# A change to a kernel

A Trainium2 kernel in raw Bass. Each change is traced through the code before it is run; then its result is given, and at the end why.

## The inputs

From the reference program:

~~~python
D_MODEL = 1024
BATCH = 1
SEQ = 512
DEPTH = 2
DEC_BATCH = 8
DEC_SEQ = 4
PAST_LEN = 2048
PAGE_SIZE = 128
N_MIXERS = 2
N_LRU_LAYERS = (DEPTH + 1) // 2
N_SWA_LAYERS = DEPTH // 2
D_RNN = D_MODEL
LRU_BLOCKS = 8
LRU_BLOCK = D_RNN // LRU_BLOCKS
CONV_W = 4
LRU_C = 8.0
N_HEADS = 16
HEAD_DIM = 64
N_KV_HEADS = 2
GROUP = N_HEADS // N_KV_HEADS
WINDOW = 128
BLK = WINDOW
QKV_DIM = (N_HEADS + 2 * N_KV_HEADS) * HEAD_DIM
D_FF = 4 * D_MODEL
ALPHA = (2.0 * DEPTH) ** 0.25
BETA = (8.0 * DEPTH) ** -0.25
LN_EPS = 1e-5
kernel_name = 'hybrid_rglru_swa_sink_decoder_step'
~~~

The reference program's inputs, by name, type and shape:

~~~text
x_prompt: float32 [1, 512, 1024]
x_sample: float32 [8, 4, 1024]
state_lru_h: float32 [1, 8, 1024]
state_lru_conv: float32 [1, 8, 3, 1024]
cache_swa_k: float32 [1, 8, 128, 2, 64]
cache_swa_v: float32 [1, 8, 128, 2, 64]
lru_w_x: float32 [1, 1024, 1024]
lru_b_x: float32 [1, 1024]
lru_w_y: float32 [1, 1024, 1024]
lru_b_y: float32 [1, 1024]
lru_conv_w: float32 [1, 4, 1024]
lru_conv_b: float32 [1, 1024]
lru_w_ga: float32 [1, 8, 128, 128]
lru_b_ga: float32 [1, 8, 128]
lru_w_gi: float32 [1, 8, 128, 128]
lru_b_gi: float32 [1, 8, 128]
lru_lam: float32 [1, 1024]
lru_w_out: float32 [1, 1024, 1024]
lru_b_out: float32 [1, 1024]
swa_w_qkv: float32 [1, 1024, 1280]
swa_b_qkv: float32 [1, 1280]
swa_sinks: float32 [1, 16]
swa_w_o: float32 [1, 1024, 1024]
swa_b_o: float32 [1, 1024]
mlp_w_up: float32 [2, 1024, 4096]
mlp_w_down: float32 [2, 4096, 1024]
ln1_g: float32 [2, 1024]
ln1_b: float32 [2, 1024]
ln2_g: float32 [2, 1024]
ln2_b: float32 [2, 1024]
~~~

## The kernel

This version passes the check below. Parts that the changes do not touch are left out, as marked.

~~~python
import numpy as np
import concourse.bass as bass
from concourse import mybir
from contextlib import ExitStack
F32 = mybir.dt.float32
F32R = mybir.dt.float32r
ALU = mybir.AluOpType
ACT = mybir.ActivationFunctionType
AX = mybir.AxisListType
D = 1024
SEQ, DEC_B, DEC_T = 512, 8, 4
NS = DEC_B * DEC_T
TOK = SEQ + NS
KT = D // 128
DFF = 4 * D
CHUNKS = DFF // 512
WIN = 128
NB = SEQ // WIN
NKV, GRP, HD = 2, 8, 64
# ... lines 20 to 22 left out
NEG = -1.0e30
HALF = [(0, 256), (256, TOK - 256)]
HW = TOK - 256
VEC = {}
# ... lines 27 to 33 left out
NVEC = _at
def step_width(T):
# ... lines 36 to 41 stand in the diff
def build(nc, xp_t, xs_t, vec, w_y, w_x, w_ga, w_gi, w_out, w_qkv, w_o, w_up, w_down,
          ck_t, cache_k, cache_v, y_t, small, k_p, v_p, k_s, v_s):
    ctx = ExitStack()
    with ctx:
        top = [nc.sbuf_base]
        def place(name, shape, dt, at=None):
            size = int(np.prod(shape[1:])) * 4
            if at is None:
                at = (top[0] + 31) // 32 * 32
                top[0] = at + size
            t = nc.alloc_sbuf_tensor_at(name, shape, dt, offset=at)
            t_at[name] = at
            return t
        t_at = {}
# ... lines 56 to 58 left out
        x_hi = place("x_hi", [128, KT, TOK], F32R)
        x_lo = place("x_lo", [128, KT, TOK], F32R)
        m_hi = place("m_hi", [128, KT, TOK], F32R)
        m_lo = place("m_lo", [128, KT, TOK], F32R)
        acc = place("acc", [128, KT, TOK], F32)
# ... lines 64 to 68 left out
        top[0] = t_at["gate_hi"] + 8 * HW * 4 + 4096
        ones = place("ones", [128, 128], F32)
# ... lines 71 to 77 stand in the diff
        xc_at = place("xc_even", [128, 2, HW], F32)
        th_g = place("th_g", [128, 2, HW], F32)
# ... lines 80 to 84 left out
        sqt = place("sqt", [128, 2, HW], F32, t_at["sq"])
# ... lines 86 to 110 left out
        v_t = place("v_t", [128, TOK], F32, t_at["m_lo"] + m_half)
        k_t = place("k_t", [128, TOK], F32, t_at["m_lo"] + m_half + 4 * TOK)
        v_tok = place("v_tok", [128, NB, 128], F32, t_at["m_lo"] + m_half + 8 * TOK)
        k_tok = place("k_tok", [128, 128], F32, t_at["m_lo"] + m_half + 8 * TOK + 2048)
# ... lines 115 to 125 stand in the diff
        def sem(name):
            return ctx.enter_context(nc.semaphore(name))
# ... lines 128 to 131 left out
        s_whi, s_wlo = sem("slab_hi_done"), sem("slab_lo_done")
        s_unit = sem("unit_done")
        s_evA, s_evV = sem("read_by_scalar"), sem("read_by_vector")
# ... lines 135 to 144 left out
        s_sqt, s_s1, s_s2 = sem("square_ready"), sem("sum_added"), sem("square_added")
        s_var, s_std = sem("variance_ready"), sem("deviation_ready")
        s_xhat, s_y, s_ylo, s_res = sem("normed"), sem("y_ready"), sem("y_lo_done"), sem("residual_done")
# ... lines 148 to 153 left out
        s_cache = sem("cache_loaded")
        s_tok = sem("token_major_transposed")
        s_tokc = sem("token_major_copied")
        s_sc, s_sm, s_max = sem("scores_done"), sem("scores_masked"), sem("max_ready")
        s_exp, s_den, s_nrm = sem("exp_done"), sem("denominators_ready"), sem("probs_normed")
        s_pt, s_pt_read = sem("probs_transposed"), sem("probs_t_copied")
        s_pv, s_ohi, s_olo = sem("values_done"), sem("mixed_hi"), sem("mixed_lo")
# ... lines 161 to 163 left out
        def psum(l, c, p, t):
            n = chunk_unit(l, c, {P1: 6, P6: 6, P7: 6, P4: 6, P5: 4, P3: 4, P2: 2}[p])
            return bank[:, (n + t) % BANKS, :]
        def V(name, a=0, n=1):
            at = VEC[name][0]
# ... lines 169 to 177 stand in the diff
                plan(("gate", s - 1), "AAAA")
            plan(("y", s), "AA")
# ... lines 180 to 187 stand in the diff
        def plan_mlp(l):
            plan(("ln", 2 * l, 1), "AV")
            plan(("first", l), "A" * 4 + "V" * 8 + "A" * 4 + "V" * 8)
            plan(("loop", l), ("AA-VAAAA-V-V---A" + "V" * 16) * (CHUNKS - 2))
# ... lines 192 to 209 left out
        def unit_of(name, L, h, m):
            if name == "down":
                return down_unit(L // 2, CHUNKS - 1, h, m)
            if h == 0:
                return mark[(name, L, 0)] + m
            return mark[(name, L, 1, 0)] + m if m < ahead(L) else mark[(name, L, 1, 1)] + m - ahead(L)
# ... lines 216 to 225 stand in the diff
            return sum(1 for r in reader[:n] if r == who)
        yv, xv, ov, qv, pv = (w.rearrange("(k p) c -> p k c", p=128) for w in (w_y, w_x, w_out, w_qkv, w_o))
# ... lines 228 to 231 left out
        job_at = {}
# ... lines 233 to 238 left out
        def arrive(k=1):
            st = turn[0] % STAGES
# ... lines 241 to 293 left out
        def frees(name, end, n=4):
            w = job_at[name][1]
            for k in range(n):
                free_at[w + k] = end
        for p in range(4):
            frees(("pair", p), mark[("y", 2 * p + 1)] + 2)
        for l in range(2):
            frees(("o", l, 0), unit_of("o", 2 * l, 1, 3) + 1)
            frees(("o", l, 1), unit_of("o", 2 * l, 1, 7) + 1)
            w0 = job_at[("mlp", l)][1]
            for c in range(CHUNKS):
                for k in range(4):
                    up_done = product_done(l, c, P4) if 0 < c < CHUNKS - 1 else up_unit(l, c, 1, 3) + 1
# ... lines 307 to 327 stand in the diff
                        src.rearrange("p (i q) -> p i q", i=2))
            return (dst[:, :, SEQ:TOK].rearrange("p i (b t) -> p b i t", t=DEC_T),
                    src.rearrange("p (b i t) -> p b i t", b=DEC_B, i=KT))
        @block.sync
        def _(sp):
            def put(st, src):
                n = int(np.prod(src.shape[1:]))
                dst = stage[:, st, 0:n]
                if len(src.shape) == 3:
                    dst = dst.rearrange("p (k c) -> p k c", k=src.shape[1])
                sp.dma_start(dst, src).then_inc(s_arrived[st], 16)
# ... lines 339 to 438 left out
        def _(act):
            A = nc.scalar.activation
            seq = [0]
            def ordered(ins):
                seq[0] += 1
                ins.then_inc(s_seqA, 1)
                return seq[0]
            def split(js):
                for j in js:
                    hi, _, raw = split_targets(j)
                    kind, w = jobs[j]
                    act.wait_ge(s_arrived[where[j][0]], where[j][1])
                    if kind == "w" and w >= SLOTS:
                        act.wait_ge(s_unit, free_at[w - SLOTS])
                    if kind == "g" and j >= 14:
                        act.wait_ge(s_unit, mark[("gate", 2 * ((j - 4) // 5) - 3)] + 4)
                    A(hi, raw, ACT.Copy).then_inc(s_whi, 1)
            def split_in(l, c, k, freed, i=0):
                j = split_no(l, c, k)
                hi, _, raw = split_targets(j)
# ... lines 459 to 462 left out
                act.wait_ge(s_unit, i * 32 + freed)
# ... lines 464 to 470 stand in the diff
                    if h == 0:
                        act.wait_ge(s_xa[k], 16)
                    elif k == 0:
# ... lines 474 to 581 left out
            def square(L, h, m):
                c0, n = HALF[h]
                pos = tile_pos(L, h, m)
# ... lines 585 to 591 stand in the diff
            act.wait_ge(s_evA, read_by(mark[("y", 7)] + 2, "A"))
            A(z[:, 1, :, :HW], z[:, 1, :, :HW], ACT.Gelu_apprx_tanh).then_inc(s_gelu, 1)
            square(0, 0, 2)
            square(0, 0, 3)
            chain_hi(7)
            def norm_stats(L, h):
                _, n = HALF[h]
# ... lines 599 to 605 left out
            def norm_apply(L, h, beside=lambda t: None):
                c0, n = HALF[h]
                idx = 2 * L + h
                for k in range(KT):
# ... lines 610 to 612 left out
                    if L < 3:
                        A(x_hi[:, k, c0:c0 + n], xhat, ACT.Identity, bias=b, scale=g)
                        A(xhat, xhat, ACT.Identity, bias=b, scale=g).then_inc(s_y, 1)
                    elif k % 2 == 0:
                        A(xhat, xhat, ACT.Identity, bias=b, scale=g).then_inc(s_yout[0], 1)
                    if k % 2:
                        beside(k // 2)
            def tiles(L, early, late):
                def beside(t):
# ... lines 622 to 628 stand in the diff
                    square(L, 1, m)
# ... lines 630 to 750 left out
            def qkv(g, h, ts=range(4)):
# ... lines 752 to 758 stand in the diff
                    else:
                        bq = dv[:, 4, i - 2:i - 1]
                        if h == 1:
                            ordered(A(q_s[:, :, i - 2, :], src[:, 256:n].rearrange("p (b t) -> p b t", t=DEC_T),
                                      ACT.Identity, bias=bq, scale=HD ** -0.5))
                        A(q_tile(i - 2)[:, c0:c0 + 256], src[:, 0:256], ACT.Identity, bias=bq, scale=HD ** -0.5)\
                            .then_inc(s_evA, 1)
            qj = [job_at[("qkv", g)][0] for g in range(3)]
            split([qj[1]])
            norm_stats(1, 1)
# ... lines 769 to 815 stand in the diff
            norm_apply(3, 1)
        @block.vector
        def _(dve):
            vt = nc.vector
            seq = [0]
            def ordered(ins):
                seq[0] += 1
                ins.then_inc(s_seqV, 1)
                dve.wait_ge(s_seqV, seq[0])
            def split(js):
                for j in js:
                    hi, lo, raw = split_targets(j)
                    dve.wait_ge(s_whi, j + 1)
                    vt.tensor_tensor(lo, raw, hi.bitcast(F32), ALU.subtract).then_inc(s_wlo, 1)
# ... lines 830 to 861 left out
            def token_sum_3(l, part):
                hi, lo = halves(0)
                if part == 0:
# ... lines 865 to 867 left out
                    vt.tensor_tensor(raw_a[:, :, 0:256], acc[:, 0:4, 256:512], hi, ALU.subtract).then_inc(s_seqV, 1)
                else:
                    dve.wait_ge(s_seqV, seq[0])
                    vt.tensor_tensor(raw_a[:, :, 0:256], raw_a[:, :, 0:256], lo, ALU.subtract).then_inc(s_ssum, 1)
            def token_sum_4(l):
                hi, lo = halves(4)
                dve.wait_ge(s_slo, 4 * l + 2)
                ordered(vt.tensor_tensor(raw_b[:, :, 0:256], hi, raw_b[:, :, 0:256], ALU.subtract))
                vt.tensor_tensor(raw_b[:, :, 0:256], raw_b[:, :, 0:256], lo, ALU.add).then_inc(s_ssum, 1)
            def token_lo(l, n, lo, hi, raw):
                dve.wait_ge(s_shi, 4 * l + n)
# ... lines 879 to 885 stand in the diff
                    dve.wait_ge(s_xhi, 4 * h + k + 1)
                    vt.tensor_tensor(x_lo[:, 2 * k:2 * k + 2, c0:c0 + n], acc[:, 2 * k:2 * k + 2, c0:c0 + n],
                                     x_hi[:, 2 * k:2 * k + 2, c0:c0 + n].bitcast(F32), ALU.subtract).then_inc(s_xlo, 1)
# ... lines 889 to 979 left out
            for s in range(8):
# ... lines 981 to 990 left out
                for k in range(CONV):
                    for t in range(2):
# ... lines 993 to 997 left out
                        else:
                            ins = vt.scalar_tensor_tensor(xp, u[:, t, k:k + 256], wk, xp, ALU.mult, ALU.add)
                        if h == 1:
# ... lines 1001 to 1005 left out
                            else:
                                ins = vt.scalar_tensor_tensor(xs, us[:, t, :, k:k + DEC_T], wk, xs, ALU.mult, ALU.add)
# ... lines 1008 to 1058 left out
            def norm_apply(L, h, after_low=lambda t: None, after_mult=lambda t: None, after_centre=lambda: None,
# ... lines 1060 to 1079 left out
                for t in range(4):
                    vt.tensor_tensor(pair(acc, t), pair(acc, t), wide(rstd), ALU.mult).then_inc(s_xhat, 1)
# ... lines 1082 to 1085 left out
            def add_tile(name, L, h, m):
                n0 = unit_of(name, L, h, m)
                tile_done(L, h, m, unit(n0), read_by(n0 + 1, "V"))
            def tiles(name, L, early, late):
                def beside(t):
# ... lines 1091 to 1097 stand in the diff
                for m in range(ahead(L)):
                    add_tile(name, L, 1, m)
# ... lines 1100 to 1281 left out
            qj = job_at[("qkv", 1)][0]
# ... lines 1283 to 1298 stand in the diff
                else:
                    mk = V("mask_rows", 0, 2 * w).rearrange("p (b c) -> p b c", b=2)
                    for v in range(2):
                        ins = vt.tensor_tensor(pr[:, 2 * v:2 * v + 2, :], src[:, 2 * v:2 * v + 2, :], mk, ALU.add)
                        if v == 0:
                            seq[0] += 1
# ... lines 1305 to 1338 stand in the diff
            norm_apply(3, 1)
        @block.gpsimd
        def _(pool):
            pt = nc.gpsimd
# ... lines 1343 to 1356 left out
            for s in range(8):
# ... lines 1358 to 1363 left out
                if s:
                    pool.wait_ge(s_unit, mark[("gate", s - 1)] + 4)
# ... lines 1366 to 1372 left out
            def add_square(L, h, m):
# ... lines 1374 to 1386 stand in the diff
                for k in range(KT):
                    a = acc[:, k, c0:c0 + n]
                    if L == 1:
                        pool.wait_ge(s_ylo, 8 * 3 + (k + 1 if h else 2))
                        pt.tensor_scalar(a, a, ALPHA, V("b_o", k), ALU.mult, ALU.add).then_inc(s_res, 1)
                    elif k % 2:
                        pool.wait_ge(s_xhat, 4 * idx + k // 2 + 1)
# ... lines 1394 to 1400 stand in the diff
            def mlp(l):
# ... lines 1402 to 1413 left out
            pool.dma_start(kc_t[:, :, :], ck_t).then_inc(s_cache, 16)
            pool.dma_start(vc[:, :, :], cache_v.rearrange("b s c -> s b c")).then_inc(s_cache, 16)
            pool.dma_start(k_s[:, 0:WIN - DEC_T, :], cache_k[:, DEC_T:WIN, :]).then_inc(s_kept, 16)
# ... lines 1417 to 1448 stand in the diff
                    mm(out, wh, xl, start=False, stop=False)
                    ins = mm(out, wl, xh, start=False, stop=(k == last))
                ins.then_inc(s_unit, 1)
# ... lines 1452 to 1457 left out
            def pair_unit(n, w0, t, h):
                free_bank(n)
                product(n, HALF[h][1], [(*slab(w0, k // 4, 256 * (k % 4) + 128 * t), *act_cols(x_hi, x_lo, k, h))
                                        for k in range(KT)])
            def quad_pieces(w0, t, h, hi=x_hi, lo=x_lo):
                return [(*slab(w0, k // 2, 512 * (k % 2) + 128 * t), *act_cols(hi, lo, k, h)) for k in range(KT)]
# ... lines 1464 to 1477 left out
            def norm_sums(L, h):
                _, n = HALF[h]
                n0 = mark[("ln", L, h)]
                pe.wait_ge(s_s1, tile_pos(L, h, 7) + 1)
                free_bank(n0)
                mm(bank[:, n0 % BANKS, :n], ones[:, :], sums[h][0][:, :n], start=True, stop=True).then_inc(s_unit, 1)
                pe.wait_ge(s_s2, tile_pos(L, h, 7) + 1)
                free_bank(n0 + 1)
                mm(bank[:, (n0 + 1) % BANKS, :n], ones[:, :], sums[h][1][:, :n], start=True, stop=True)\
                    .then_inc(s_unit, 1)
# ... lines 1488 to 1504 left out
            def group_by_half(n0, h, pieces_of, ready, middle=None, early=3):
                width = HALF[h][1]
                for t in range(4):
# ... lines 1508 to 1514 stand in the diff
                    if k == KT - 1:
                        ins.then_inc(s_unit, 1)
                for k in range(4):
                    for on in ready(k):
                        pe.wait_ge(*on)
                    for t in range(4):
                        step(t, k)
                    if middle and k == early:
                        middle()
                for t in range(4):
                    for k in range(4, KT):
                        if t == 0:
                            for on in ready(k):
                                pe.wait_ge(*on)
                        step(t, k)
# ... lines 1530 to 1567 left out
            def first_tiles(n0, j, pieces_of):
                def step(t, k):
                    one_step(n0, t, k, 0, pieces_of)
                for pair in ((0, 1), (2, 3)):
                    for t in pair:
                        free_bank(n0 + t)
                    for k in range(KT - 2):
                        pe.wait_ge(s_wlo, j + 1 + k // 2)
# ... lines 1576 to 1579 left out
                pe.wait_ge(s_wlo, j + 4)
                pe.wait_ge(s_plo, 7)
# ... lines 1582 to 1591 stand in the diff
                            n0 = unit_of("o", L, 0, m)
                            if m == 0:
                                first_tiles(n0, j, lambda t: quad_pieces(w0, t, 0, *src))
                            if m == 4:
# ... lines 1596 to 1617 stand in the diff
                for m in range(4):
                    down_bank(l, c, h, m, i)
                for k in range(4):
                    pe.wait_ge(s_hlo, i * 8 + (t0 + k + 1))
                    if h == 0 and 0 < c < CHUNKS - 1:
                        pe.wait_ge(s_wlo, i * SPLITS + (split_no(l, c, DOWN[k]) + 1))
                    elif h == 0:
                        pe.wait_ge(s_wlo, slabs_of(l, c) + 5 + k)
# ... lines 1626 to 1708 left out
            def mlp(l):
# ... lines 1710 to 1731 left out
                up(l, last, 1, w0, ts=(0,))
# ... lines 1733 to 1742 stand in the diff
                    w = step_width(T)
                    for v in range(2):
                        for e in range(2):
                            ins = mm(bank[:, b0 + v, 256 * e:256 * e + w],
# ... lines 1747 to 1752 stand in the diff
                                b = 4 * bq + j
                                out = bank[32 * j:32 * j + 32, b0 + v, 256 * bq:256 * bq + WIN + NS]
                                qs = q_s[HD * v:HD * v + HD, b, :, :]
                                mm(out[:, 0:WIN], qs, kc_t[HD * v:HD * v + HD, b, :], start=True, stop=True)
# ... lines 1757 to 1850 stand in the diff
           lru_w_x, lru_b_x, lru_w_y, lru_b_y, lru_conv_w, lru_conv_b,
# ... lines 1852 to 1873 left out
    rows = np.full((128, 2, WIN + NS), NEG, np.float32)
# ... lines 1875 to 1919 left out
~~~

## The check

Each version is built for the chip and then run in the instruction-level simulator with its race detector on. The run must end, and the outputs must be finite and agree with the reference within bounds. A version can fail by a data race, a semaphore race, a deadlock, NaN or inf, wrong values, a read of memory that it has not written, or a refusal by the build. The simulator fills memory that was never written with NaN and refuses most reads of bytes that still belong to an earlier tile.

## Change 1, to the kernel above

~~~diff
--- before.py
+++ after.py
@@ -36,6 +36,8 @@
     return WIN + NS if T == 16 else (WIN if T < 4 else 2 * WIN)
 def tile_pos(L, h, m):
     return 16 * L + 8 * h + m
+TILES = (0, 1, 2, 4, 5, 6, 3, 7, 8, 12, 9, 13, 10, 14, 11, 15, 16)
+PROBS = 3
 STAGES = 4
 SLOTS = 8
 BANKS = 8
@@ -71,7 +73,6 @@
         dv = place("dv", [128, 12, KT], F32)
         tiny = place("tiny", [128, 8, KT], F32)
         out_small = place("out_small", [128, KT, 9 * 4], F32)
-        scratch = (top[0] + 31) // 32 * 32
         z = place("z", [128, 2, 2, HW], F32)
         sq = place("sq", [128, 2, HW], F32)
         th_r = place("th_r", [128, 2, HW], F32)
@@ -115,11 +116,12 @@
         kv_new = place("kv_new", [NS, 2, 128], F32, t_at["m_lo"] + m_half + 8 * TOK + 2560)
         q_a = place("q_a", [128, 4, SEQ], F32, t_at["m_hi"])
         q_b = place("q_b", [128, 4, SEQ], F32, t_at["m_lo"])
-        probs = place("probs", [128, 4, 4, 256], F32, scratch)
+        probs = place("probs", [128, PROBS, 4, 256], F32, t_at["sq"])
+        sqt_late = place("sqt_late", [128, 2, HW], F32, t_at["z"] + 8 * HW)
         probs_t = place("probs_t", [128, 2, 2, 512], F32, t_at["gate_hi"])
         stat = place("stat", [128, 4, 8, 4], F32, t_at["xc_lo"])
         q_s = place("q_s", [128, DEC_B, KT, DEC_T], F32, t_at["xc_hi"])
-        assert scratch + 16384 <= top[0]
+        assert t_at["sq"] + PROBS * 4096 <= t_at["sum_b"]
         def q_tile(i):
             return (q_a if i < 4 else q_b)[:, i % 4, :]
         bank = ctx.enter_context(nc.psum_tensor("bank", [128, BANKS, 512], F32))
@@ -169,9 +171,16 @@
             return vecs[:, at + a:at + a + n]
         reader = []
         mark = {}
-        def plan(name, who):
+        special = {}
+        def plan(name, who, banks=()):
             mark[name] = len(reader)
+            for k, b in enumerate(banks):
+                special[len(reader) + k] = b
             reader.extend(who)
+        def bank_of(n):
+            return special[n] if n in special else n % BANKS
+        def used_before(n):
+            return max(k for k in range(n) if bank_of(k) == bank_of(n))
         for s in range(8):
             plan(("x", s), "AA")
             if s:
@@ -180,8 +189,8 @@
         plan(("gate", 7), "AAAA")
         def ahead(L):
             return 2 if L == 0 else 1
-        def plan_tiles(name, L):
-            plan((name, L, 0), "V" * 8)
+        def plan_tiles(name, L, banks=()):
+            plan((name, L, 0), "V" * 8, banks)
             plan((name, L, 1, 0), "V" * ahead(L))
             plan(("ln", L, 0), "AV")
             plan((name, L, 1, 1), "V" * (8 - ahead(L)))
@@ -216,10 +225,18 @@
         plan_tiles("o", 0)
         plan_mlp(0)
         plan(("ln", 1, 1), "AV")
-        for g, h in ((0, 0), (1, 0), (0, 1), (1, 1), (2, 0), (2, 1)):
-            plan(("qkv", g, h), "AAAA" if g < 2 else "AA")
-        mark["attention"] = len(reader)
-        plan_tiles("o", 2)
+        plan(("qkv", 0, 0), "AAAA")
+        plan(("qkv", 1, 0), "AAAA")
+        ab = [(mark[("qkv", 0, 0)] + k) % BANKS for k in range(BANKS)]
+        PV, FILL, SCORE, TRANS = ab[0], ab[1:4], ab[4:6], ab[6:8]
+        plan(("qkv", 0, 1), "AAAA", ab[0:4])
+        plan(("qkv", 1, 1), "AA", FILL[0:2])
+        plan(("qkv", 2, 0), "AA", (FILL[2], FILL[0]))
+        plan(("qkv", 1, 1, 2), "AA", FILL[0:2])
+        plan(("qkv", 2, 1), "AA", (FILL[2], FILL[0]))
+        def qkv_unit(g, h, t):
+            return mark[("qkv", 1, 1, 2)] + t - 2 if (g, h) == (1, 1) and t >= 2 else mark[("qkv", g, h)] + t
+        plan_tiles("o", 2, [FILL[(m + 1) % 3] for m in range(KT)])
         plan_mlp(1)
         plan(("ln", 3, 1), "AV")
         def read_by(n, who):
@@ -307,21 +324,25 @@
                     free_at[w0 + 8 * c + k] = up_done
                     free_at[w0 + 8 * c + 4 + k] = down_unit(l, c, 1, 7) + 1
         for g, n in enumerate((4, 4, 2)):
-            frees(("qkv", g), mark[("qkv", g, 1)] + n, n)
+            frees(("qkv", g), qkv_unit(g, 1, n - 1) + 1, n)
         def next_jobs(s):
             p, h = s // 2, s % 2
             j = (job_at[("pair", p + 1)] if p < 3 else job_at[("o", 0, 0)])[0]
             return range(j, j + 2) if h == 0 else range(j + 2, j + (5 if p < 3 else 4))
         def next_slabs(name):
             return range(job_at[name][0], job_at[name][0] + 4)
-        def score_bank(T):
-            return (mark["attention"] + 2 * (T % 2)) % BANKS
-        def trans_bank(kb):
-            return (mark["attention"] + 4 + kb) % BANKS
-        def pv_bank(T):
-            return (mark["attention"] + 6 + T % 2) % BANKS
-        def mixed(T, dst):
-            src = bank[:, pv_bank(T), 0:256]
+        def qk_units(T):
+            if T == 16:
+                return qkv_unit(2, 1, 1)
+            h, i = T // 8, 2 * (T % 4) + 3
+            return max(qkv_unit(0, h, 0), qkv_unit(i // 4, h, i % 4))
+        def w_o_slab(o):
+            return job_at[("o", 1, 0)][0] + o - 3 if 3 <= o < 11 else None
+        def mixed_now(o):
+            return () if o < 2 else (o - 1,) if o < 7 else (6, 7) if o == 7 else (o,)
+        def mixed(o, dst):
+            T = TILES[o]
+            src = bank[:, PV, 256 * (o % 2):256 * (o % 2) + 256]
             if T < 16:
                 n, i = T // 4, 2 * (T % 4)
                 return (dst[:, i:i + 2, WIN * n:WIN * n + WIN],
@@ -464,7 +485,7 @@
                 A(hi, raw, ACT.Copy).then_inc(s_whi, 1)
             def unit(n):
                 act.wait_ge(s_unit, n + 1)
-                return bank[:, n % BANKS, :]
+                return bank[:, bank_of(n), :]
             def x_split(h, ks=range(4)):
                 c0, n = HALF[h]
                 for k in ks:
@@ -585,7 +606,7 @@
                 act.wait_ge(s_evV, read_by(unit_of("down" if L % 2 else "o", L, h, m) + 1, "V"))
                 if pos >= 2:
                     act.wait_ge(s_s2, pos - 1)
-                A(sqt[:, pos % 2, :n], acc[:, m, c0:c0 + n], ACT.Square).then_inc(s_sqt, 1)
+                A((sqt_late if L == 2 else sqt)[:, pos % 2, :n], acc[:, m, c0:c0 + n], ACT.Square).then_inc(s_sqt, 1)
             square(0, 0, 0)
             square(0, 0, 1)
             chain_root(7, last)
@@ -622,7 +643,7 @@
                     if t:
                         square(L, 1, 2 + t)
                         split(late[t - 1:t])
-                for m in range(4 if L == 0 else 0, KT):
+                for m in range(4 if L == 0 else KT, KT):
                     split(early[m:m + 1])
                     square(L, 0, m)
                 for m in range(ahead(L)):
@@ -752,7 +773,7 @@
                 c0, n = HALF[h]
                 for t in ts:
                     i = 4 * g + t
-                    src = unit(mark[("qkv", g, h)] + t)[:, :n]
+                    src = unit(qkv_unit(g, h, t))[:, :n]
                     if i < 2:
                         A((k_t if i == 0 else v_t)[:, c0:c0 + n], src, ACT.Identity, bias=V("b_qkv", i))\
                             .then_inc(s_evA, 1)
@@ -769,47 +790,61 @@
             split(range(qj[1] + 1, qj[1] + 4))
             qkv(0, 0)
             norm_apply(1, 1, lambda t: qkv(1, 0, [t]))
-            qkv(0, 1)
+            def exponentials(o):
+                w = step_width(TILES[o])
+                act.wait_ge(s_max, o + 1)
+                for e in range(4):
+                    pr = probs[:, o % PROBS, e, 0:w]
+                    ordered(A(pr, pr, ACT.Exp, bias=stat[:, o % 4, 1, e:e + 1], accum_out=stat[:, o % 4, 2, e:e + 1]))
+                A(stat[:, o % 4, 4, :], stat[:, o % 4, 3, :], ACT.Exp).then_inc(s_exp, 1)
+            def take_transposes(o):
+                act.wait_ge(s_pt, o + 1)
+                if o >= 2:
+                    act.wait_ge(s_pv, o - 1)
+                ins = A(probs_t[:, o % 2, 0, :], bank[:, TRANS[0], :], ACT.Copy)
+                if step_width(TILES[o]) > WIN:
+                    ordered(ins)
+                    rows = NS if TILES[o] == 16 else 128
+                    ins = A(probs_t[0:rows, o % 2, 1, :], bank[0:rows, TRANS[1], :], ACT.Copy)
+                ins.then_inc(s_pt_read, 1)
+            def take_mixed(o):
+                act.wait_ge(s_pv, o + 1)
+                dst, src = mixed(o, x_hi)
+                A(dst, src, ACT.Copy).then_inc(s_ohi, 1)
+            qkv(0, 1, [0])
+            exponentials(0)
+            qkv(0, 1, [1, 2, 3])
             split([qj[2], qj[2] + 1])
-            qkv(1, 1)
+            exponentials(1)
+            qkv(1, 1, [0])
+            exponentials(2)
+            qkv(1, 1, [1])
+            take_transposes(0)
+            qkv(2, 0, [0])
+            take_transposes(1)
+            exponentials(3)
             act.wait_ge(s_tok, 1)
-            A(v_tok[:, :, :], bank[:, score_bank(1), :].rearrange("p (n d) -> p n d", n=NB), ACT.Copy)\
+            A(v_tok[:, :, :], bank[:, FILL[1], :].rearrange("p (n d) -> p n d", n=NB), ACT.Copy).then_inc(s_tokc, 1)
+            act.wait_ge(s_tok, 2)
+            A(k_tok[:, :], bank[:, FILL[2], 0:128], ACT.Copy).then_inc(s_tokc, 1)
+            A(kv_new[:, :, :], bank[0:NS, FILL[2], 128:384].rearrange("p (n d) -> p n d", n=2), ACT.Copy)\
                 .then_inc(s_tokc, 1)
-            act.wait_ge(s_tok, 2)
-            A(k_tok[:, :], bank[:, score_bank(1) + 1, 0:128], ACT.Copy).then_inc(s_tokc, 1)
-            A(kv_new[:, :, :], bank[0:NS, score_bank(1) + 1, 128:384].rearrange("p (n d) -> p n d", n=2), ACT.Copy)\
-                .then_inc(s_tokc, 1)
-            oj = job_at[("o", 1, 0)][0]
-            def exponentials(T):
-                w = step_width(T)
-                act.wait_ge(s_max, T + 1)
-                for e in range(4):
-                    pr = probs[:, T % 4, e, 0:w]
-                    ordered(A(pr, pr, ACT.Exp, bias=stat[:, T % 4, 1, e:e + 1], accum_out=stat[:, T % 4, 2, e:e + 1]))
-                A(stat[:, T % 4, 4, :], stat[:, T % 4, 3, :], ACT.Exp).then_inc(s_exp, 1)
-            exponentials(0)
-            qkv(2, 0, range(2))
-            qkv(2, 1, range(2))
-            exponentials(1)
-            for it in range(17 + 2):
-                if it + 2 < 17:
-                    exponentials(it + 2)
-                if it < 17:
-                    act.wait_ge(s_pt, it + 1)
-                    if it >= 2:
-                        act.wait_ge(s_pv, it - 1)
-                    ins = A(probs_t[:, it % 2, 0, :], bank[:, trans_bank(0), :], ACT.Copy)
-                    if step_width(it) > WIN:
-                        ordered(ins)
-                        rows = NS if it == 16 else 128
-                        ins = A(probs_t[0:rows, it % 2, 1, :], bank[0:rows, trans_bank(1), :], ACT.Copy)
-                    ins.then_inc(s_pt_read, 1)
-                if it >= 2:
-                    act.wait_ge(s_pv, it - 1)
-                    dst, src = mixed(it - 2, x_hi)
-                    A(dst, src, ACT.Copy).then_inc(s_ohi, 1)
-                if it % 2 == 0 and it < 16:
-                    split([oj + it // 2])
+            qkv(2, 0, [1])
+            take_mixed(0)
+            for o in range(2, 17):
+                take_transposes(o)
+                if w_o_slab(o) is not None:
+                    split([w_o_slab(o)])
+                if o + 2 < 17:
+                    exponentials(o + 2)
+                if o in (2, 3):
+                    qkv(1, 1, [o])
+                elif o in (5, 6):
+                    qkv(2, 1, [o - 5])
+                for v in mixed_now(o):
+                    take_mixed(v)
+                if 8 <= o < 16:
+                    square(2, 0, o - 8)
             tiles(2, (), next_slabs(("mlp", 1)))
             mlp(1)
             norm_stats(3, 1)
@@ -879,7 +914,7 @@
                 vt.tensor_tensor(lo, raw, hi.bitcast(F32), ALU.subtract).then_inc(s_slo, 1)
             def unit(n):
                 dve.wait_ge(s_unit, n + 1)
-                return bank[:, n % BANKS, :]
+                return bank[:, bank_of(n), :]
             def x_split(h, ks=range(4)):
                 c0, n = HALF[h]
                 for k in ks:
@@ -1091,7 +1126,7 @@
                     add_tile(name, L, 1, 3 + t)
                     if t:
                         split(late[t - 1:t])
-                for m in range(4 if L == 0 else 0, KT):
+                for m in range(4 if L == 0 else KT, KT):
                     add_tile(name, L, 0, m)
                     if m % 2:
                         split(early[m // 2:m // 2 + 1])
@@ -1283,16 +1318,15 @@
             split([qj])
             norm_stats(1, 1)
             norm_apply(1, 1, after_centre=lambda: split([qj + 1, qj + 2]), after_root=lambda: split([qj + 3]))
-            split(range(qj + 4, qj + 6))
-            oj = job_at[("o", 1, 0)][0]
-            def mask_max(T):
+            def mask_max(o):
+                T = TILES[o]
                 w = step_width(T)
-                st = stat[:, T % 4]
-                dve.wait_ge(s_sc, T + 1)
-                if T >= 4:
-                    dve.wait_ge(s_pt, T - 3)
-                pr = probs[:, T % 4, :, 0:w]
-                src = bank[:, score_bank(T):score_bank(T) + 2, :].rearrange("p v (i c) -> p (v i) c", i=2)[:, :, 0:w]
+                st = stat[:, o % 4]
+                dve.wait_ge(s_sc, o + 1)
+                if o >= PROBS:
+                    dve.wait_ge(s_pt, o - PROBS + 1)
+                pr = probs[:, o % PROBS, :, 0:w]
+                src = bank[:, SCORE[0]:SCORE[0] + 2, :].rearrange("p v (i c) -> p (v i) c", i=2)[:, :, 0:w]
                 if T < 16:
                     mk = V("mask", 2 * WIN - w, w).rearrange("p (o c) -> p o c", o=1).broadcast_to([128, 4, w])
                     vt.tensor_tensor(pr, src, mk, ALU.add).then_inc(s_sm, 1)
@@ -1305,34 +1339,45 @@
                             ins.then_inc(s_seqV, 1)
                     ins.then_inc(s_sm, 1)
                 sink = V("sinks", 4 * (T % 4), 4) if T < 16 else V("sink_rows", 0, 4)
-                dve.wait_ge(s_sm, T + 1)
+                dve.wait_ge(s_sm, o + 1)
                 ordered(vt.tensor_reduce(st[:, 0, :], pr, AX.X, ALU.max))
                 ordered(vt.tensor_tensor(st[:, 0, :], st[:, 0, :], sink, ALU.max))
                 seq[0] += 1
                 vt.tensor_tensor(st[:, 3, :], sink, st[:, 0, :], ALU.subtract).then_inc(s_seqV, 1)
                 vt.tensor_scalar(st[:, 1, :], st[:, 0, :], -1.0, None, ALU.mult).then_inc(s_max, 1)
-            def denominators(T):
-                st = stat[:, T % 4]
-                dve.wait_ge(s_exp, T + 1)
+            def denominators(o):
+                st = stat[:, o % 4]
+                dve.wait_ge(s_exp, o + 1)
                 ordered(vt.tensor_tensor(st[:, 5, :], st[:, 2, :], st[:, 4, :], ALU.add))
                 vt.reciprocal(st[:, 6, :], st[:, 5, :]).then_inc(s_den, 1)
+            def mixed_lo(o):
+                dve.wait_ge(s_ohi, o + 1)
+                dst, src = mixed(o, x_lo)
+                hi, _ = mixed(o, x_hi)
+                vt.tensor_tensor(dst, src, hi.bitcast(F32), ALU.subtract).then_inc(s_olo, 1)
             mask_max(0)
             mask_max(1)
             denominators(0)
+            split(range(qj + 4, qj + 6))
             mask_max(2)
             denominators(1)
-            for it in range(17 + 2):
-                if it + 3 < 17:
-                    mask_max(it + 3)
-                if it + 2 < 17:
-                    denominators(it + 2)
-                if it >= 2:
-                    dve.wait_ge(s_ohi, it - 1)
-                    dst, src = mixed(it - 2, x_lo)
-                    hi, _ = mixed(it - 2, x_hi)
-                    vt.tensor_tensor(dst, src, hi.bitcast(F32), ALU.subtract).then_inc(s_olo, 1)
-            dve.wait_ge(s_wlo, oj + 8)
-            dve.wait_ge(s_res, 16)
+            mask_max(3)
+            denominators(2)
+            mask_max(4)
+            denominators(3)
+            mixed_lo(0)
+            for o in range(2, 17):
+                if o + 3 < 17:
+                    mask_max(o + 3)
+                if o == 8:
+                    dve.wait_ge(s_res, 16)
+                if 8 <= o < 16:
+                    add_tile("o", 2, 0, o - 8)
+                for v in mixed_now(o):
+                    mixed_lo(v)
+                if o + 2 < 17:
+                    denominators(o + 2)
+            dve.wait_ge(s_wlo, job_at[("o", 1, 0)][0] + 8)
             tiles("o", 2, (), next_slabs(("mlp", 1)))
             mlp(1)
             norm_stats(3, 1)
@@ -1374,13 +1419,14 @@
                 _, n = HALF[h]
                 pos = tile_pos(L, h, m)
                 s2 = sums[h][1]
+                squares = sqt_late if L == 2 else sqt
                 pool.wait_ge(s_sqt, pos + 1)
                 if pos:
                     pool.wait_ge(s_s2, pos)
                 if m == 0:
-                    pt.tensor_copy(s2[:, :n], sqt[:, pos % 2, :n]).then_inc(s_s2, 1)
+                    pt.tensor_copy(s2[:, :n], squares[:, pos % 2, :n]).then_inc(s_s2, 1)
                 else:
-                    pt.tensor_tensor(s2[:, :n], sqt[:, pos % 2, :n], s2[:, :n], ALU.add).then_inc(s_s2, 1)
+                    pt.tensor_tensor(s2[:, :n], squares[:, pos % 2, :n], s2[:, :n], ALU.add).then_inc(s_s2, 1)
             def residual(L, h):
                 c0, n = HALF[h]
                 idx = 2 * L + h
@@ -1394,7 +1440,7 @@
                         pt.tensor_scalar(a, a, V("ln_g", L * KT + k), V("ln_b", L * KT + k), ALU.mult, ALU.add)\
                           .then_inc(s_yout[1], 1)
             def tiles(L):
-                for pos in range(2 * KT):
+                for pos in range(KT if L else 0, 2 * KT):
                     if (L, pos) == (0, 4):
                         low_product(7)
                     add_square(L, pos // KT, pos % KT)
@@ -1417,32 +1463,37 @@
             pool.dma_start(v_s[:, 0:WIN - DEC_T, :], cache_v[:, DEC_T:WIN, :]).then_inc(s_kept, 16)
             pool.dma_start(small, out_small[:, :, :]).then_inc(s_kept, 16)
             mlp(0)
-            oj = job_at[("o", 1, 0)][0]
-            for T in range(17):
-                w = step_width(T)
-                pool.wait_ge(s_den, T + 1)
+            def normalise(o):
+                w = step_width(TILES[o])
+                pool.wait_ge(s_den, o + 1)
                 for e in range(4):
-                    pr = probs[:, T % 4, e, 0:w]
-                    pt.tensor_scalar(pr, pr, stat[:, T % 4, 6, e:e + 1], 1.0, ALU.mult, ALU.mult).then_inc(s_nrm, 1)
-                if T in (1, 3, 5, 7, 9, 11, 13, 16):
-                    j = oj + T // 2 - T // 16
+                    pr = probs[:, o % PROBS, e, 0:w]
+                    pt.tensor_scalar(pr, pr, stat[:, o % 4, 6, e:e + 1], 1.0, ALU.mult, ALU.mult).then_inc(s_nrm, 1)
+            for o in range(4):
+                normalise(o)
+            for o in range(2, 17):
+                j = w_o_slab(o)
+                if j is not None:
                     hi, lo, raw = split_targets(j)
                     pool.wait_ge(s_whi, j + 1)
                     pool.wait_ge(s_wlo, j)
                     pt.tensor_tensor(lo, raw, hi.bitcast(F32), ALU.subtract).then_inc(s_wlo, 1)
+                if 8 <= o - 1 < 16:
+                    add_square(2, 0, o - 9)
+                if o + 2 < 17:
+                    normalise(o + 2)
             tiles(2)
             mlp(1)
         @block.tensor
         def _(pe):
             mm = nc.tensor.matmul
             def free_bank(n):
-                prev = n - BANKS
-                if prev >= floor[0]:
+                if n >= BANKS:
+                    prev = used_before(n)
                     who = reader[prev]
                     pe.wait_ge(s_evA if who == "A" else s_evV, read_by(prev + 1, who))
-            floor = [0]
             def product(n, width, pieces):
-                out = bank[:, n % BANKS, :width]
+                out = bank[:, bank_of(n), :width]
                 last = len(pieces) - 1
                 for k, (wh, wl, xh, xl) in enumerate(pieces):
                     mm(out, wh, xh, start=(k == 0), stop=False)
@@ -1508,7 +1559,7 @@
                     free_bank(n0 + t)
                 def step(t, k):
                     wh, wl, xh, xl = pieces_of(t)[k]
-                    out = bank[:, (n0 + t) % BANKS, :width]
+                    out = bank[:, bank_of(n0 + t), :width]
                     mm(out, wh, xh, start=(k == 0), stop=False)
                     mm(out, wh, xl, start=False, stop=False)
                     ins = mm(out, wl, xh, start=False, stop=(k == KT - 1))
@@ -1582,10 +1633,17 @@
                 for t in range(4):
                     for k in range(KT - 2, KT):
                         step(t, k)
-            def project(l, between={}):
+            def late_tile(m):
+                j, w0 = job_at[("o", 1, m // 4)]
+                n0 = unit_of("o", 2, 0, m)
+                pe.wait_ge(s_wlo, j + 4)
+                pe.wait_ge(s_olo, 8)
+                free_bank(n0)
+                product(n0, HALF[0][1], quad_pieces(w0, m % 4, 0))
+            def project(l):
                 L = 2 * l
                 src = (m_hi, m_lo) if l == 0 else (x_hi, x_lo)
-                for h in range(2):
+                for h in range(l, 2):
                     for m in range(KT):
                         j, w0 = job_at[("o", l, m // 4)]
                         if l == 0 and h == 0:
@@ -1596,22 +1654,20 @@
                                 group_by_half(n0, 0, lambda t: quad_pieces(w0, t, 0, *src),
                                               lambda k: ((s_wlo, j + 1 + k // 2),))
                             continue
-                        if h == 0 and m % 4 == 0:
-                            pe.wait_ge(s_wlo, j + 4)
                         if (h, m) == (1, ahead(L)):
                             norm_sums(L, 0)
                         if l == 0 and m < 2 and h == 1:
                             if m == 0:
                                 two_tiles(unit_of("o", L, 1, 0), lambda t: quad_pieces(w0, t, 1, *src))
                             continue
-                        if l == 1 and h == 0 and m in (0, 4, 6):
-                            pe.wait_ge(*((s_sm, 17) if m == 0 else (s_pt_read, 17) if m == 4 else (s_olo, 17)))
+                        if l == 1 and m == 0:
+                            pe.wait_ge(s_sm, 17)
+                            pe.wait_ge(s_pt_read, 17)
+                            pe.wait_ge(s_olo, 17)
                         n0 = unit_of("o", L, h, m)
                         free_bank(n0)
                         pieces = quad_pieces(w0, m % 4, h, *src)
                         product(n0, HALF[h][1], pieces)
-                        if h == 0 and m in between:
-                            between[m]()
             def down(l, c, h, w0, i=0):
                 t0 = (CHUNKS * l + c) * 8 + 4 * h + 2
                 width = HALF[h][1]
@@ -1733,10 +1789,11 @@
                 norm_sums(2 * l + 1, 0)
                 up(l, last, 1, w0, ts=(1, 2, 3))
                 down(l, last, 1, w0)
-            def scores(T):
-                b0 = score_bank(T)
-                if T >= 2:
-                    pe.wait_ge(s_sm, T - 1)
+            def scores(o):
+                T, b0 = TILES[o], SCORE[0]
+                if o:
+                    pe.wait_ge(s_sm, o)
+                pe.wait_ge(s_evA, read_by(qk_units(T) + 1, "A"))
                 if T < 16:
                     n = T // 4
                     lo = 0 if n == 0 else WIN * (n - 1)
@@ -1747,6 +1804,7 @@
                                      q_tile(2 * (T % 4) + e)[HD * v:HD * v + HD, WIN * n:WIN * n + WIN],
                                      k_t[HD * v:HD * v + HD, lo:lo + w], start=True, stop=True)
                 else:
+                    pe.wait_ge(s_cache, 32)
                     for v in range(2):
                         for bq in range(2):
                             for j in range(4):
@@ -1757,94 +1815,96 @@
                                 ins = mm(out[:, WIN:WIN + NS], qs, k_t[HD * v:HD * v + HD, SEQ:TOK],
                                          start=True, stop=True)
                 ins.then_inc(s_sc, 1)
-            def transposes(T):
-                w = step_width(T)
-                pe.wait_ge(s_nrm, 4 * T + 4)
-                if T:
-                    pe.wait_ge(s_pt_read, T)
+            def transposes(o):
+                w = step_width(TILES[o])
+                pe.wait_ge(s_nrm, 4 * o + 4)
+                if o:
+                    pe.wait_ge(s_pt_read, o)
                 for kb in range(2 if w > WIN else 1):
                     wk = min(WIN, w - WIN * kb)
                     for e in range(4):
-                        ins = nc.tensor.transpose(bank[0:wk, trans_bank(kb), 128 * e:128 * e + 128],
-                                                  probs[:, T % 4, e, WIN * kb:WIN * kb + wk], ident)
+                        ins = nc.tensor.transpose(bank[0:wk, TRANS[kb], 128 * e:128 * e + 128],
+                                                  probs[:, o % PROBS, e, WIN * kb:WIN * kb + wk], ident)
                 ins.then_inc(s_pt, 1)
-            def values(T):
-                pe.wait_ge(s_pt_read, T + 1)
-                if T >= 2:
-                    pe.wait_ge(s_olo, T - 1)
+            def values(o):
+                T = TILES[o]
+                pe.wait_ge(s_pt_read, o + 1)
+                if o >= 2:
+                    pe.wait_ge(s_olo, o - 1)
+                else:
+                    pe.wait_ge(s_tokc, 3)
                 for v in range(2):
-                    out = bank[HD * v:HD * v + HD, pv_bank(T), 0:256]
+                    out = bank[HD * v:HD * v + HD, PV, 256 * (o % 2):256 * (o % 2) + 256]
                     if T < 16:
                         n = T // 4
                         blocks = [n] if n == 0 else [n - 1, n]
                         for kb, blk in enumerate(blocks):
                             ins = mm(out, v_tok[:, blk, HD * v:HD * v + HD],
-                                     probs_t[:, T % 2, kb, 256 * v:256 * v + 256],
+                                     probs_t[:, o % 2, kb, 256 * v:256 * v + 256],
                                      start=(kb == 0), stop=(kb == len(blocks) - 1))
                     else:
                         for b in range(DEC_B):
                             at = 128 * (2 * v + b // 4) + 32 * (b % 4)
                             mm(out[:, 32 * b:32 * b + 32], vc[:, b, HD * v:HD * v + HD],
-                               probs_t[:, T % 2, 0, at:at + 32], start=True, stop=False)
+                               probs_t[:, o % 2, 0, at:at + 32], start=True, stop=False)
                             ins = mm(out[:, 32 * b:32 * b + 32], kv_new[:, 1, HD * v:HD * v + HD],
-                                     probs_t[0:NS, T % 2, 1, at:at + 32], start=False, stop=True)
+                                     probs_t[0:NS, o % 2, 1, at:at + 32], start=False, stop=True)
                 ins.then_inc(s_pv, 1)
             project(0)
             mlp(0)
-            def qkv(g, h, only=None):
+            def qkv_group(g, h, middle=None):
                 j, w0 = job_at[("qkv", g)]
-                nu = 4 if g < 2 else 2
-                n0 = mark[("qkv", g, h)]
-                if h == 0 and g == 1:
-                    group_by_half(n0, h, lambda t: quad_pieces(w0, t, h), lambda k: ((s_wlo, j + k // 2 + 1),))
+                group_by_half(qkv_unit(g, h, 0), h, lambda t: quad_pieces(w0, t, h),
+                              lambda k: ((s_wlo, j + k // 2 + 1), (s_ylo, 8 * (2 + h) + k + 1)), middle)
+            def qkv(g, h, t):
+                j, w0 = job_at[("qkv", g)]
+                n0 = qkv_unit(g, h, t)
+                if g == 2:
+                    pe.wait_ge(s_wlo, j + 2)
+                    pair_unit(n0, w0, t, h)
                     return
-                if h == 0 and g == 2 and not only:
-                    pe.wait_ge(s_wlo, j + nu)
-                if g == 0:
-                    group_by_half(n0, h, lambda t: quad_pieces(w0, t, h),
-                                  lambda k: ((s_wlo, j + k // 2 + 1), (s_ylo, 8 * (2 + h) + k + 1)),
-                                  (lambda: norm_sums(1, 1)) if h == 0 else None)
-                    return
-                if g == 2:
-                    pair_unit(n0 + only, w0, only, h)
-                    return
-                for t in range(nu):
-                    free_bank(n0 + t)
-                    product(n0 + t, HALF[h][1], quad_pieces(w0, t, h))
-            for g, h in ((0, 0), (1, 0), (0, 1), (1, 1)):
-                qkv(g, h)
+                free_bank(n0)
+                product(n0, HALF[h][1], quad_pieces(w0, t, h))
             ident = V("ident", 0, 128)
-            tb = score_bank(1)
+            qkv_group(0, 0, lambda: norm_sums(1, 1))
+            qkv_group(1, 0)
+            qkv_group(0, 1, lambda: scores(0))
+            scores(1)
+            qkv(1, 1, 0)
+            scores(2)
+            qkv(1, 1, 1)
+            pe.wait_ge(s_evA, read_by(qkv_unit(1, 0, 3) + 1, "A"))
+            transposes(0)
+            scores(3)
             qkv(2, 0, 0)
-            pe.wait_ge(s_evA, read_by(mark[("qkv", 2, 0)], "A"))
-            pe.wait_ge(s_evV, read_by(mark[("qkv", 2, 0)], "V"))
-            scores(0)
+            transposes(1)
+            scores(4)
+            pe.wait_ge(s_evA, read_by(qkv_unit(2, 0, 0) + 1, "A"))
             for n in range(NB):
-                ins = nc.tensor.transpose(bank[:, tb, 128 * n:128 * n + 128], v_t[:, 128 * n:128 * n + 128], ident)
+                ins = nc.tensor.transpose(bank[:, FILL[1], 128 * n:128 * n + 128], v_t[:, 128 * n:128 * n + 128], ident)
             ins.then_inc(s_tok, 1)
-            nc.tensor.transpose(bank[:, tb + 1, 0:128], k_t[:, SEQ - 128:SEQ], ident)
-            nc.tensor.transpose(bank[0:NS, tb + 1, 128:256], k_t[:, SEQ:TOK], ident)
-            nc.tensor.transpose(bank[0:NS, tb + 1, 256:384], v_t[:, SEQ:TOK], ident).then_inc(s_tok, 1)
+            nc.tensor.transpose(bank[:, FILL[2], 0:128], k_t[:, SEQ - 128:SEQ], ident)
+            nc.tensor.transpose(bank[0:NS, FILL[2], 128:256], k_t[:, SEQ:TOK], ident)
+            nc.tensor.transpose(bank[0:NS, FILL[2], 256:384], v_t[:, SEQ:TOK], ident).then_inc(s_tok, 1)
             qkv(2, 0, 1)
-            pe.wait_ge(s_tokc, 3)
-            scores(1)
-            qkv(2, 1, 0)
-            qkv(2, 1, 1)
-            scores(2)
-            pe.wait_ge(s_evA, read_by(mark["attention"], "A"))
-            scores(3)
-            for T in range(16):
-                transposes(T)
-                if T == 12:
-                    pe.wait_ge(s_cache, 32)
-                if T + 4 < 17:
-                    scores(T + 4)
-                if T:
-                    values(T - 1)
-            floor[0] = mark["attention"]
-            transposes(16)
-            values(15)
-            project(1, {1: lambda: values(16)})
+            values(0)
+            for o in range(2, 17):
+                transposes(o)
+                if o + 3 < 17:
+                    scores(o + 3)
+                if o in (2, 3):
+                    if o == 3:
+                        pe.wait_ge(s_tokc, 1)
+                    qkv(1, 1, o)
+                elif o in (5, 6):
+                    if o == 5:
+                        pe.wait_ge(s_tokc, 3)
+                    qkv(2, 1, o - 5)
+                elif 8 <= o < 16:
+                    late_tile(o - 8)
+                for v in mixed_now(o):
+                    values(v)
+            project(1)
             mlp(1)
             norm_sums(3, 1)
 def kernel(x_prompt, x_sample, state_lru_h, state_lru_conv, cache_swa_k, cache_swa_v,
~~~

### Trace

1. The diff in order.
 - `TILES`, `PROBS = 3`: tile order and probability slot count.
 - Space: `scratch` removed; `probs` moves to `t_at["sq"]`; `sqt_late` goes at z + 8·HW; a new assert.
 - `plan`/`special`/`bank_of`/`used_before`: PSUM bank choice becomes explicit.
 - Plan: qkv(0,1) on ab[0:4]; qkv(1,1) cut in two; o(2) half 0 on the FILL banks; PV, SCORE and TRANS taken from ab.
 - `qk_units`, `w_o_slab`, `mixed_now`; `mixed` uses half of bank PV, 256·(o%2).
 - ACT: `sqt_late` for L = 2, squares moved into attention, new attention order.
 - DVE: `mask_max`, `denominators`, `mixed_lo` and `add_tile` interleaved.
 - Pool: `normalise`, slab lows, `add_square(2,0,·)` interleaved; `tiles` starts at KT for L = 2.
 - PE: `free_bank` by `used_before`, `late_tile`, `project(1)` half 1 only, `scores`/`transposes`/`values` reordered, and `scores(0)` as the `middle` of `qkv_group(0, 1)`.

2. Space. HW = 544 − 256 = 288. `z` is 2·2·288·4 = 4608 bytes, so `sqt_late` starts at z+2304, has 2304 bytes and ends at z+4608, where `sq` begins. `probs` is 3·4096 = 12288 bytes from `sq`, disjoint from it. The assert keeps it below `sum_b`. The other aliases (lines 86 to 110) are left out, so nothing is concluded on them.

3. Does the plan order equal PE issue order? Plan: ln(1,1), qkv00 ×4, qkv10 ×4, qkv01 ×4, qkv11 t0,1, qkv20 t0,1, qkv11 t2,3, qkv21 t0,1, o(2,0). PE: group (0,0) with `norm_sums(1, 1)` in the middle, before the first `k == KT - 1` increment; (1,0); (0,1); (1,1,0); (1,1,1); (2,0,0); (2,0,1); at o = 2, 3 (1,1,2) and (1,1,3); at o = 5, 6 (2,1,·); then late tiles. Equal. ACT takes the units in that order too, so `s_evA` counts mean what `read_by` says.

4. Is `used_before` ever empty? `free_bank` calls it only for n ≥ 8. The first eight units have the default banks 0 to 7, so the maximum exists.

5. Late tiles. `late_tile(0)` at o = 8 waits `s_olo` ≥ 8. TILES[0:8] = 0,1,2,4,5,6,3,7, all T < 8, which is columns 0 to 255: the right half. DVE reaches `mixed_lo(7)` at o = 7. Slabs oj to oj+3 are lowered by Pool at o = 3 to 6, before o = 8. Tile 3 on FILL[1] waits for DVE's read of tile 0, taken at DVE's o = 8. No cycle is found: `mask_max(11)` needs `scores(11)` (PE, o = 8) and `s_pt` ≥ 9 (`transposes(8)`), both before `late_tile(0)`.

6. Counts of squares. ACT squares m = o−8 for o = 8 to 15; Pool adds m = o−9 for o = 9 to 16. Both are 0 to 7, and `tiles` continues at pos 8. `add_square` and `square` name the same `sqt_late` for L = 2. These agree.

7. Probability slots. `mask_max(3)` writes slot 0 after `s_pt` ≥ 1, so transposes(0) has read it. The last, `mask_max(16)`, waits s_pt ≥ 14, that is transposes(13), and 16%3 = 13%3 = 1. Closed.

8. Who has read the SCORE banks when `scores(0)` writes them? Let a = mark of qkv(0,0). SCORE = ab[4:6] are the banks of units a+4 and a+5, qkv(1,0) t = 0 and 1. `scores(0)` skips `if o: pe.wait_ge(s_sm, o)` and waits only `s_evA >= read_by(qk_units(0) + 1, "A")`. For T = 0, i = 3 and h = 0, so `qk_units(0)` = a+3. That covers ACT's reads up to a+3, not a+4 or a+5. The group's `free_bank` covers ab[0:4], whose previous users are a to a+3; nothing about a+4 or a+5 either.

9. Does another wait close it? `middle` runs after k = 3, and `ready(3)` waits `s_ylo` ≥ 8·3 + 4 = 28, the fourth tile's low part of norm (1,1). ACT's loop is `for k ... .then_inc(s_y, 1)`, then `if k % 2: beside(k // 2)`, and beside is `qkv(1, 0, [t])`. By k = 3, `beside(0)` (bank SCORE[0]) is before it in ACT's queue, so unit a+4 is plausibly covered by the chain through s_y. `beside(1)`, which reads unit a+5 in bank SCORE[1], comes after the k = 3 increment. Nothing printed makes `s_ylo` = 28 depend on it. The producer of `s_ylo` lies in left-out lines; a low part needs only x_hi and xhat of that tile.

10. So `mm(bank[:, b0 + 1, 256 * e:...])` of scores(0), with w = 128, writes columns 0:128 and 256:384 of bank ab[5], while ACT's read of qkv(1,0) t = 1, columns 0:256, is unordered with it. The bytes overlap. By contrast, `transposes(0)` has an explicit wait `read_by(qkv_unit(1, 0, 3) + 1, "A")` for the TRANS banks; `scores(0)` has none and is issued earlier.

11. PV. `values(o)` writes half o%2 and waits `s_olo` ≥ o−1, so only orders up to o−2 are read out. At o = 7, PE issues values(6) then values(7); the waits of values(7) are `s_pt_read` ≥ 8 and `s_olo` ≥ 6. ACT's `take_mixed(6)` starts at s_pv = 7 and reads half 0 of the same bank and partitions while PE writes half 1. In "PSUM — Partial Sum Buffer" the Trainium skill states that two engines on one bank × quadrant collide even at disjoint columns and must be guarded by bank. In the steady part, DVE's `mixed_lo(o-1)` against values(o) is equally unordered: `scores(o+3)` proves only the mask add of order o+2, issued before `mixed_lo(o-1)` on DVE. Formerly the two parities had separate banks.

12. Rest, briefly. `values(0)` waits `s_tokc` ≥ 3; v_t and k_t are complete since evA through qkv(2,0,0) is waited before the token transposes. FILL[1] is rewritten by qkv(1,1,3) after `s_tokc` ≥ 1 and FILL[2] by qkv(2,1,0) after 3. `project(1)` waits s_sm, s_pt_read and s_olo at 17 before default banks return. Closed.

13. Weighing. Values, counts and progress look consistent, so no deadlock or wrong index is expected. Two orderings are missing: scores(0) over ACT's unread unit a+5 in SCORE[1], with overlapping bytes, met first; and the shared PV bank, where PE writes beside ACT's and DVE's reads. The first may be saved only by left-out lines, the second only by a checker blind to disjoint columns. Forecast: a race report on PSUM.

Verdict before the run: it fails with a data race (chance of passing: 15 in 100).

### Result

The version failed with a data race.

~~~text
PsumBankConflict: PSUM bank conflict (core 0): PE WRITE(bank) and the earlier Activation READ(bank) both use PSUM bank 5, partitions 0-31, and nothing orders them: the earlier instruction is Activation instruction #470 and engine PE is only synchronized with Activation instructions through #469.
Prior Instruction I-1541 : ACT Activation wait:S[unit_done]>=334 out=[dt.float32@q_a_107_set+1536:[[2048, 128], [1, 256]]] in=[dt.float32@bank_set+2560:[[4096, 128], [1, 256]], dt.float32@dv_63_set+35:[[96, 128], [1, 1]], 0.125, 0] func=ActivationFunctionType.Identity  update:S[read_by_scalar]++1
Current Instruction I-9320 :  PE Matmult out=[dt.float32@bank_set+2560:[[4096, 128], [1, 128]]] in=[dt.float32@k_t_103_set+34816:[[544, 64], [1, 128]], dt.float32@q_a_107_set+131072:[[2048, 64], [1, 128]]] start_tensor_calc=True stop_tensor_calc=True tile_size=(64, 128) tile_position=(64, 0) 
~~~

## Trying a fix

Steps 8 to 10: Activation #470 waits `unit_done` >= 334, so it reads unit a+5 = 333 in bank 5; PE's `scores(0)` is synchronized only through #469. It must wait for that read. Step 11's `PV` sharing needs `values(o)` to wait for `s_olo` >= o.

~~~diff
--- before.py
+++ after.py
@@ -1794,4 +1794,6 @@
                 if o:
                     pe.wait_ge(s_sm, o)
+                else:
+                    pe.wait_ge(s_evA, read_by(qkv_unit(1, 0, 1) + 1, "A"))
                 pe.wait_ge(s_evA, read_by(qk_units(T) + 1, "A"))
                 if T < 16:
@@ -1830,6 +1832,6 @@
                 T = TILES[o]
                 pe.wait_ge(s_pt_read, o + 1)
-                if o >= 2:
-                    pe.wait_ge(s_olo, o - 1)
+                if o:
+                    pe.wait_ge(s_olo, o)
                 else:
                     pe.wait_ge(s_tokc, 3)
~~~

The first wait covers both SCORE banks; ACT's read of unit 333 needs only `qkv_group(1, 0)`, already issued. The second orders every PV read before the next write. `mixed_lo(o - 1)` needs only scores, transposes and late tiles that PE issues before `values(o)`, and `values(0)` keeps the `s_tokc` wait for later ones, so no cycle appears. The left-out aliases around `sq` and `z` remain the main risk of a hidden fault. Chance of passing: 66 in 100.

The patched version passed the check.

The pass confirms that, in the simulator, both waits leave no reported conflict and no deadlock; the patched version was not run on a chip. The first wait cures the reported fault. No run tested the `PV` wait alone; it gives up the overlap of `values(o)` with the reading of order o−1. The forecast's "needs only scores, transposes and late tiles" is false: `take_mixed` waits `act.wait_ge(s_pv, o + 1)`, so `mixed_lo(o - 1)` also needs `values(o - 1)`, issued earlier too. ACT's queue also puts `qkv(1, 1, [o])` and `qkv(2, 1, [o - 5])` ahead of some `take_mixed` calls, so those projection units are needed as well; PE issues them before the `values` call that waits. The forecast's "needs only `qkv_group(1, 0)`" is too narrow in the same way: ACT reads unit 333 after `norm_stats(1, 1)` and `qkv(0, 0)`, so it also needs `norm_sums(1, 1)` and `qkv_group(0, 0)`, which PE has issued by then. The conclusion that no cycle appears stands.

## Why change 1 failed

The rule is from the PSUM page of the Trainium skill: two engines must not use one bank × quadrant at once, so software must order them. Before the change, `scores(0)` followed `pe.wait_ge(s_evA, read_by(mark[("qkv", 2, 0)], "A"))`, which covered these reads. The matmul overwrites columns being read, so a chip would be harmed whenever the timings meet (not run).

The trace in hindsight. The forecast before the first run was right, and steps 8 to 10 decided it. Step 9 left the producer of `s_ylo` open because its lines are left out; the message settles that it does not cover the read, and with it step 13's doubt about left-out lines saving this access.

Step 11's shared PV bank was not reached by the first run, and the try mended it together with the first fault, so it remains a likely second conflict that no run showed. In the patched version `s_olo` ≥ o holds PE until both reads of order o−1 are done. The aliases that step 2 left open brought no failure in the check of the patched version.

To carry over. When PSUM banks are reassigned or work is moved earlier, take each write to a bank, the first one after the move included, and find what orders it after the earlier reads of that bank by other engines on the same quadrants; a wait for the operands' producers need not do it. Disjoint columns of one bank on the same quadrants need the same ordering between engines as the same bytes.
